# A change to a kernel

A Trainium2 kernel in Tile. Each change is traced through the code before it is run; then its result is given, and at the end why.

## The inputs

From the reference program:

~~~python
D_MODEL = 1024
BATCH = 1
SEQ = 1024
DEPTH = 1
HEAD_DIM = 64
HEADS_PER_GROUP = 4
DILATED_GROUPS = ((128, 1), (512, 4), (2048, 16))
N_GROUPS = len(DILATED_GROUPS)
N_ATTN_HEADS = N_GROUPS * HEADS_PER_GROUP
ATTN_WIDTH = N_ATTN_HEADS * HEAD_DIM
ATTN_OUT_WIDTH = HEADS_PER_GROUP * HEAD_DIM
ROT_DIM = HEAD_DIM // 4
ROPE_THETA = 500000.0
BLOCK = 128
POOL_WINDOWS = (2, 4, 8, 16)
POOL_GROUP_WIDTH = 128
POOL_WIDTH = len(POOL_WINDOWS) * POOL_GROUP_WIDTH
N_BRANCHES = 2
IN_WIDTH = 3 * ATTN_WIDTH + POOL_WIDTH + N_BRANCHES * D_MODEL
D_FF = 2816
RMS_EPS = 1e-6
kernel_name = "hybrid_dilated_attn_pool_macaron_block"
_drawn_inputs = setup_inputs
def setup_inputs(seed: int = 0) -> dict:
    key = jax.random.key(seed)
    ks = jax.random.split(key, 20)
    f32 = jnp.float32
    def nrm(k, shape, fan_in):
        return jax.random.normal(k, shape, f32) * (fan_in ** -0.5)
    def gain(k, shape):
        return 1.0 + 0.02 * jax.random.normal(k, shape, f32)
    L = DEPTH
    return {
        "x": jax.random.normal(ks[0], (BATCH, SEQ, D_MODEL), f32),
        "ffn1_norm": gain(ks[1], (L, D_MODEL)),
        "ffn1_w1": nrm(ks[2], (L, D_MODEL, D_FF), D_MODEL),
        "ffn1_w3": nrm(ks[3], (L, D_MODEL, D_FF), D_MODEL),
        "ffn1_w2": nrm(ks[4], (L, D_FF, D_MODEL), D_FF),
        "mix_norm": gain(ks[5], (L, D_MODEL)),
        "w_in": nrm(ks[6], (L, D_MODEL, IN_WIDTH), D_MODEL),
        "w_branch_attn": nrm(ks[7], (L, ATTN_OUT_WIDTH, D_MODEL), ATTN_OUT_WIDTH),
        "w_branch_pool": nrm(ks[8], (L, POOL_WIDTH, D_MODEL), POOL_WIDTH),
        "pool_w": nrm(ks[9], (L, len(POOL_WINDOWS), POOL_GROUP_WIDTH, POOL_GROUP_WIDTH), POOL_GROUP_WIDTH),
        "pool_scale": gain(ks[10], (L, POOL_WIDTH)),
        "w_out": nrm(ks[11], (L, D_MODEL, D_MODEL), D_MODEL),
        "ffn2_norm": gain(ks[12], (L, D_MODEL)),
        "ffn2_w1": nrm(ks[13], (L, D_MODEL, D_FF), D_MODEL),
        "ffn2_w3": nrm(ks[14], (L, D_MODEL, D_FF), D_MODEL),
        "ffn2_w2": nrm(ks[15], (L, D_FF, D_MODEL), D_FF),
        "final_norm": gain(ks[16], (D_MODEL,)),
    }
def setup_inputs(seed=0):
    import zlib
    import numpy as np
    out = dict(_drawn_inputs(seed))
    spreads = {}
    factors = {'ffn1_norm': 6.117,
     'mix_norm': 5.766,
     'pool_scale': 17.093,
     'ffn2_norm': 24.269,
     'final_norm': 8.19}
    for name, (base, spread) in spreads.items():
        noise = np.random.default_rng([zlib.crc32(name.encode()), seed]).standard_normal(out[name].shape)
        drawn = base * np.exp(spread * noise) if base else spread * noise
        out[name] = __import__('jax').numpy.asarray(drawn.astype(out[name].dtype))
    for name, factor in factors.items():
        out[name] = (out[name] * factor).astype(out[name].dtype)
    return out
~~~

## The kernel

This version passes the check below. Parts that the changes do not touch are left out, as marked.

~~~python
import math
from contextlib import ExitStack
import numpy as np
import concourse.bass as bass
import concourse.tile as tile
from concourse import mybir
from concourse._compat import with_exitstack
F32 = mybir.dt.float32
F32R = mybir.dt.float32r
AF = mybir.ActivationFunctionType
OP = mybir.AluOpType
AX = mybir.AxisListType
P = 128
S = 1024
D = 1024
NT = S // P
KT = D // P
DFF = 2816
NFT = DFF // P
EPS = 1e-6
HALF = 512
# ... lines 22 to 28 left out
RAW_BUFS = 7
TMP_BUFS = 3
RING = 4
# ... lines 32 to 38 left out
class Stream:
    def __init__(self, nc, pool):
        self.nc, self.pool = nc, pool
        self.pieces, self.tiles = [], {}
        self.depth = self.n_loaded = self.n_used = self.n_back = 0
    def load(self):
        while self.n_loaded < min(len(self.pieces), self.n_back + self.depth):
            j = self.n_loaded
            src, shape = self.pieces[j]
            t = self.pool.tile([P, 1024], F32, tag="raw", bufs=RAW_BUFS, name=f"raw{j}")
            n = math.prod(shape)
            v = t[:, :n]
            if len(shape) == 2:
                v = v.rearrange("p (a c) -> p a c", a=shape[0])
            self.nc.sync.dma_start(v, src)
            self.tiles[j] = v
            self.n_loaded += 1
    def get(self):
        j = self.n_used
        self.n_used += 1
        return self.tiles.pop(j)
    def back(self, n=1):
        self.n_back += n
        self.load()
class Weights:
    def __init__(self, nc, stream, pool, n):
        self.nc, self.stream, self.pool, self.n = nc, stream, pool, n
        self.ready = {}
        self.n_split = self.n_used = 0
        self.free, self.later = set(), []
    def fill(self):
        while self.n_split < W_BUFS:
            self._split(eng=(self.nc.vector, self.nc.gpsimd)[self.n_split % 2])
    def _tile(self, tag, j):
        return self.pool.tile([P, 1024], F32R, tag=tag, bufs=W_BUFS, name=f"{tag}{j}")
    def _split(self, eng=None, later=False):
# ... lines 75 to 78 left out
        raw = self.stream.get()
        n = raw.shape[1]
        hi, lo = self._tile("whi", j), self._tile("wlo", j)
        self.nc.scalar.activation(hi[:, :n], raw[:, :n], AF.Copy)
        eng = eng or self.nc.gpsimd
        def lower():
            step = 512 if eng is self.nc.gpsimd else n
            for c in range(0, n, step):
                c = slice(c, min(c + step, n))
                eng.tensor_tensor(lo[:, c], raw[:, c], hi[:, c].bitcast(F32), op=OP.subtract)
            self.stream.back()
        self.ready[j] = (hi, lo)
        self.n_split += 1
        if later:
            self.later.append(lower)
        else:
            lower()
    def get(self):
        j = self.n_used
        self.n_used += 1
        return self.ready.pop(j) + (j,)
    def done(self, *ws, eng=None, later=False):
        self.free.update(w[2] for w in ws)
        while self.n_split - W_BUFS in self.free:
            self._split(eng, later)
NPAIR = NFT // 2
PAIRS = [slice(j, min(j + 2, NPAIR)) for j in range(0, NPAIR, 2)]
class Product:
    def __init__(self, left, right, loads, drops, to):
        self.left, self.right, self.loads, self.drops, self.to = left, right, loads, drops, to
DOWN = [
# ... lines 110 to 119 stand in the diff
    rh, rl = hi_lo_r
    return ((lh, rh), (lh, rl), (ll, rh))
@with_exitstack
def tile_block(
    ctx: ExitStack,
    tc: tile.TileContext,
    x,
    x_t,
    ffn1_norm,
    mix_norm,
    ffn2_norm,
    final_norm,
    w1a,
    w3a,
    w2a,
# ... lines 135 to 150 left out
):
    nc = tc.nc
    ve, ac, gp, pe = nc.vector, nc.scalar, nc.gpsimd, nc.tensor
    def sbuf(name, side="left", bufs=1):
        return tc.tile_pool(name=name, bufs=bufs, side=side, reuse_waits="tile")
    consts = ctx.enter_context(sbuf("consts"))
    keep = ctx.enter_context(sbuf("keep", "right"))
    small = ctx.enter_context(sbuf("small", bufs=4))
    psum = ctx.enter_context(tc.tile_pool(name="psum", bufs=4, space=bass.MemoryType.PSUM))
    dram = ctx.enter_context(tc.tile_pool(name="dram", bufs=1, space=bass.MemoryType.DRAM))
    def bank(tag, name):
        return psum.tile([P, HALF], F32, tag=tag, name=name)
    def tmp(name):
        return keep.tile([P, 1024], F32, tag="tmp", bufs=TMP_BUFS, name=name)
    def row(name):
# ... lines 166 to 171 stand in the diff
    ve.memset(ones, 1.0)
    ve.memset(mhalf, -0.5)
    h = []
    def load_gain(src, name):
        t = keep.tile([P, D], F32, tag="gain", bufs=1, name=f"gain_{name}")
        nc.scalar.dma_start(t, src.to_broadcast([P, D]))
        return t
    raws = Stream(nc, keep)
    def ffn_pieces(w1, w3, w2):
        for j in range(NPAIR):
            for w in (w1, w3):
                raws.pieces += [(w[2 * j], (1024,)), (w[2 * j + 1], (1024,))]
        by = w2.rearrange("(j o p) c -> o p j c", o=2, p=P)
        for m in DOWN:
            for js in PAIRS:
                for k, n in m.loads:
                    raws.pieces.append((by[k][:, js, n * HALF:(n + 1) * HALF], (js.stop - js.start, HALF)))
    ffn_pieces(w1a, w3a, w2a)
    n_first = len(raws.pieces)
    pieces = []
    for u in range(HPAIRS * GROUPS):
        pieces.extend((w_qkv[u, j], 768) for j in range(4))
    gate_pieces = [((w_ga[d], 1024), (w_gb[d], 1024)) for d in range(KT)]
    pieces.extend(gate_pieces[0])
    pieces.extend((w_pin[g], 1024) for g in range(4))
    pieces.append((pool_w, 512))
    for d in range(KT):
        if d < KT - 1:
            pieces.extend(gate_pieces[d + 1])
        pieces.append((w_ab[d], 768))
        if d < KT - 2:
            pieces.append((w_o[d * P:(d + 1) * P, :], 1024))
    pieces.extend((w_o[d * P:(d + 1) * P, :], 1024) for d in range(KT - 2, KT))
    raws.pieces += [(p, (n,)) for p, n in pieces]
    ffn_pieces(w1b, w3b, w2b)
    def inv_rms(t, y, name):
        st = small.tile([P, 2], F32, tag="nst", name=f"nst_{name}{t}")
        ac.activation(y, h[t], AF.Square, accum_out=st[:, 0:1])
# ... lines 210 to 217 stand in the diff
    def transposed(t, y, b, name):
        p = bank("acc", f"nt_{name}{t}_{b}")
        pv = p.rearrange("p (k q) -> p k q", k=4)
        for k in range(4):
            kt = 4 * b + k
            pe.transpose(pv[:, k, :], y[:, kt * P:(kt + 1) * P], ident)
        return pv
    def norm_cols(t, y, name):
        for b in range(2):
            pv = transposed(t, y, b, name)
            hi = xhi[:, 4 * b:4 * b + 4, t * P:(t + 1) * P]
            lo = xlo[:, 4 * b:4 * b + 4, t * P:(t + 1) * P]
            ac.activation(hi, pv, AF.Copy)
            ve.tensor_tensor(lo, pv, hi.bitcast(F32), op=OP.subtract)
    def mm_cols(p, w, half, ks=range(KT)):
        cols = slice(half * HALF, (half + 1) * HALF)
        for k in ks:
# ... lines 235 to 255 stand in the diff
        def split(src, n):
            w = fp.tile([P, 2, HALF], F32R, tag="wc", bufs=4, name=f"wc_{name}{n}")
            ac.activation(w[:, 0], src, AF.Copy)
            n_lo[0] += 1
            eng = ve if n_lo[0] % 3 == 0 else gp
            eng.tensor_tensor(w[:, 1], src, w[:, 0].bitcast(F32), op=OP.subtract)
            return w
        def product(p, w, x, start=True):
            hi, lo = X[x]
            for k in range(4):
                r = slice(k * P, (k + 1) * P)
                for q, (a, b) in enumerate(three((w[:, 0, r], w[:, 1, r]), (hi[:, k, :], lo[:, k, :]))):
                    pe.matmul(p, a, b, start=(start and k == 0 and q == 0), stop=(k == 3 and q == 2),
                              skip_group_check=not start)
        class Quad:
            def __init__(self, j, which):
                self.n = f"{j}{'ab'[which]}"
                r0, r1 = raws.get(), raws.get()
                self.a = (r0[:, :HALF], r0[:, HALF:], r1[:, :HALF], r1[:, HALF:])
                self.bank = {}
            def run(self, m):
                a11, a12, a21, a22 = self.a
                n = self.n
                if m == 1:
                    src = a11
                elif m == 2:
                    src = a12
                elif m == 4:
                    src = a22
                elif m == 6:
                    self.s1 = half_tile("s", f"{n}1")
                    ve.tensor_tensor(self.s1, a21, a22, op=OP.add)
                    self.s2 = half_tile("s", f"{n}2")
                    ve.tensor_tensor(self.s2, self.s1, a11, op=OP.subtract)
                    src = self.s2
                elif m == 7:
                    src = half_tile("s", f"{n}3")
                    ve.tensor_tensor(src, a11, a21, op=OP.subtract)
                elif m == 5:
                    src = self.s1
                else:
                    src = half_tile("s", f"{n}4")
                    ve.tensor_tensor(src, a12, self.s2, op=OP.subtract)
                w = split(src, f"{n}{m}")
                x = {1: "b11", 2: "b21", 3: "b22", 4: "t4", 5: "t1", 6: "t2", 7: "t3"}[m]
                key = {1: "x", 2: "x", 5: "v", 3: "v"}.get(m, m)
                if m not in (2, 3):
                    self.bank[key] = bank("mm" if key in ("x", "v") else "acc", f"u_{name}{n}{m}")
                product(self.bank[key], w, x, start=m not in (2, 3))
# ... lines 305 to 311 stand in the diff
            def a(m):
                p = A.run(m)
                u2, u3, c22 = y[0][:, highs], y[1][:, lows], y[1][:, highs]
                if m == 1:
                    ac.activation(u2, p, AF.Copy)
                elif m == 6:
                    ve.tensor_tensor(u2, p, u2, op=OP.add)
                elif m == 2:
                    ac.activation(y[0][:, lows], p, AF.Silu)
                elif m == 7:
                    ve.tensor_tensor(u3, p, u2, op=OP.add)
                elif m == 5:
                    ve.tensor_tensor(c22, p, u3, op=OP.add)
                    ac.activation(c22, c22, AF.Silu)
                elif m == 4:
                    ve.scalar_tensor_tensor(u3, p, -1.0, u3, op0=OP.mult, op1=OP.add)
                    ac.activation(u3, u3, AF.Silu)
                else:
# ... lines 330 to 337 stand in the diff
                elif m == 6:
                    ve.tensor_tensor(u[2], p, u[2], op=OP.add)
                elif m == 2:
                    ve.tensor_tensor(y[0][:, lows], p, y[0][:, lows], op=OP.mult)
                elif m == 7:
                    u[3] = half_tile("u", f"{j}3")
                    ve.tensor_tensor(u[3], p, u[2], op=OP.add)
                elif m == 5:
                    c = half_tile("u", f"{j}4")
                    ve.tensor_tensor(c, p, u[3], op=OP.add)
                    ve.tensor_tensor(y[1][:, highs], y[1][:, highs], c, op=OP.mult)
                elif m == 4:
                    ve.scalar_tensor_tensor(u[3], p, -1.0, u[3], op0=OP.mult, op1=OP.add)
                    ve.tensor_tensor(y[1][:, lows], y[1][:, lows], u[3], op=OP.mult)
                else:
                    ve.tensor_tensor(u[2], p, u[2], op=OP.add)
                    ve.tensor_tensor(y[0][:, highs], y[0][:, highs], u[2], op=OP.mult)
            if first:
                a(1), b(1), a(2), b(2)
                for m in (6, 7, 5, 4, 3):
                    a(m)
                for m in (6, 7, 5, 4, 3):
                    b(m)
            else:
                for m in (1, 6, 2, 7, 5, 4, 3):
# ... lines 363 to 368 stand in the diff
            both = row(f"gb_{name}{j}")
            ve.tensor_tensor(both, y[0], y[1], op=OP.add)
            d = row(f"gd_{name}{j}")
            ve.tensor_tensor(d[:, lows], a21, a11, op=OP.subtract)
            ve.tensor_tensor(d[:, highs], a12, a22, op=OP.subtract)
            e = half_tile("u", f"{j}5")
            ve.tensor_tensor(e, a11, a22, op=OP.add)
            spill(2, a11)
            spill(3, a22)
            spill(0, e)
            spill(4, both[:, lows])
            spill(1, both[:, highs])
# ... lines 381 to 440 stand in the diff
    ac.activation(warm, mhalf, AF.Silu)
# ... lines 442 to 448 stand in the diff
    xraw = {}
    def load_x(half):
        for b in range(4):
            xraw[half, b] = h_tile(f"xraw{half}_{b}").rearrange("p (a c) -> p a c", a=2)
            nc.sync.dma_start(xraw[half, b], x_t[half, b])
    def rms_factor(half):
        sq = [spool.tile([P, 2, HALF], F32, name=f"squares{half}_{i}", tag="squares", bufs=2) for i in range(2)]
        for b in range(4):
            raw = xraw[half, b]
            s = sq[b > 0]
            gp.tensor_tensor(s[:, 0], raw[:, 0, :], raw[:, 0, :], op=OP.mult)
            ac.activation(s[:, 1], raw[:, 1, :], AF.Square)
            if b > 0:
                ve.tensor_tensor(sq[0], sq[0], s, op=OP.add)
        sq = sq[0]
        ve.tensor_tensor(sq[:, 0], sq[:, 0], sq[:, 1], op=OP.add)
        p = bank("acc", f"sum{half}")
# ... lines 466 to 468 left out
        ve.tensor_scalar(r[:, 0], p[:, 0:8:2], 1.0 / D, EPS, op0=OP.mult, op1=OP.add)
        gp.tensor_tensor(r[:, 1], r[:, 0], mhalf.to_broadcast([P, 4]), op=OP.pow)
        y = sq[:, 1]
        p = bank("acc", f"fac{half}")
        for j in range(4):
            c = slice(j * P, (j + 1) * P)
            ve.tensor_scalar(y[:, c], ident, r[:, 1, j:j + 1], None, op0=OP.mult)
            pe.matmul(p[:, c], ones, y[:, c], start=(j == 0), stop=(j == 3))
        ac.activation(factor[:, half * HALF:(half + 1) * HALF], p, AF.Copy)
    def normalize(half, k):
        v = xraw[half, k // 2][:, k % 2, :]
        ve.scalar_tensor_tensor(v, v, gain1[:, k:k + 1], factor[:, half * HALF:(half + 1) * HALF],
                                op0=OP.mult, op1=OP.mult)
        return v
    raws.depth = 2
    load_x(0)
    raws.load()
    load_x(1)
    raws.depth = 4
    raws.load()
    mix_gain = load_gain(mix_norm, "mix")
    rms_factor(0)
    for k in range(KT):
        v = normalize(0, k)
        put(X, "b11" if k < 4 else "b21", (k % 4,), v, (ve, gp)[k % 2])
    rms_factor(1)
    for k in range(4):
        k = (k,)
        c12, c22 = normalize(1, k[0]), normalize(1, k[0] + 4)
        c11, c21 = (xraw[0, i // 2][:, i % 2, :] for i in (k[0], k[0] + 4))
        put(X, "b22", k, c22, gp)
        ve.tensor_tensor(c11, c12, c11, op=OP.subtract)
        ve.tensor_tensor(c12, c22, c12, op=OP.subtract)
        put(X, "t1", k, c11, gp)
        put(X, "t3", k, c12, ve)
        ve.tensor_tensor(c22, c22, c11, op=OP.subtract)
        put(X, "t2", k, c22, ve)
# ... lines 506 to 534 stand in the diff
    W.fill()
    att_t = [
        tuple(keep.tile([P, S], F32R, tag="raw", bufs=RAW_BUFS, name=f"att{part}{hp}") for part in ("hi", "lo"))
        for hp in range(HPAIRS)
    ]
    gated, w_gate = {}, {}
    def gate(n, j):
        d, half = divmod(n, 2)
        if half == 0:
            w_gate[d, j] = W.get()
        w = w_gate[d, j]
        p = bank("mm", f"gate{n}_{j}")
        mm_cols(p, w, half)
        if half == 1:
            W.done(w)
        gated[n, j] = p
    def open_gate(n, j):
        if j == 0:
            gated[n] = tmp(f"gate{n}").rearrange("p (a c) -> p a c", a=2)
        ac.activation(gated[n][:, j, :], gated.pop((n, j)), AF.Sigmoid)
# ... lines 555 to 558 left out
    att = ExitStack()
    apool = att.enter_context(sbuf("apool"))
    a2 = att.enter_context(sbuf("a2", bufs=2))
    rope = keep.tile([P, GROUPS * NT, 32], F32, tag="gain", bufs=1, name="rope")
# ... lines 563 to 567 left out
    gp.memset(ring_lo[HD:].bitcast(F32), 0.0)
    units = [(hp, g) for hp in range(HPAIRS) for g in range(GROUPS)]
    steps = [(u, i) for u in range(len(units)) for i in range(NT)]
# ... lines 571 to 573 left out
    def qkv(s, part):
        u, i = steps[s]
        t0, step, _ = tokens(units[u][1], i)
        if part == 0:
            T[s] = {"pq": bank("mm", f"pq{s}")}
        if i == 0:
            uw.setdefault(u, []).append(W.get())
        p = T[s]["pq"][:, :384]
        cols = slice(t0, t0 + step * (P - 1) + 1, step)
        for j in range(2):
            k = 2 * part + j
            w = tuple(v[:, j * 384:(j + 1) * 384] for v in uw[u][part][:2])
            for q, (a, b) in enumerate(three((xhi[:, k, cols], xlo[:, k, cols]), w)):
                pe.matmul(p, a, b, start=(k == 0 and q == 0), stop=(k == KT - 1 and q == 2))
    def release(s, part):
        if s is not None and 0 <= s < len(steps) and steps[s][1] == NT - 1:
            W.done(uw[steps[s][0]][part], eng=(gp, ve, ve, gp)[part], later=part == 1)
    def rotate(s):
        u, i = steps[s]
        g = units[u][1]
        d = T[s]
        p = d.pop("pq")
        qk = a2.tile([P, 4, HD], F32, tag="qk", name=f"qk{s}")
        d["qk"] = qk
        ac.activation(qk, p[:, :256].rearrange("p (a c) -> p a c", a=4), AF.Copy)
        v = a2.tile([P, 2, P], F32R, tag="v", bufs=5, name=f"v{s}")
        d["v"] = v
        pv = p[:, 256:384]
        ac.activation(v[:, 0, :], pv, AF.Copy)
# ... lines 603 to 607 left out
        ve.tensor_tensor(rt[:, 0], qk[:, :, 0:16], cc, op=OP.mult)
        ve.tensor_tensor(rt[:, 1, :, 0:8], qk[:, :, 8:16], s1, op=OP.mult)
        ve.tensor_tensor(rt[:, 1, :, 8:16], qk[:, :, 0:8], s2, op=OP.mult)
        ve.tensor_tensor(qk[:, :, 0:16], rt[:, 0], rt[:, 1], op=OP.add)
        ve.tensor_tensor(v[:, 1, :], pv, v[:, 0, :].bitcast(F32), op=OP.subtract)
    def trans_qk(s):
        d = T[s]
        p = bank("acc", f"tq{s}")[:, :2 * P].rearrange("p (a c) -> p a c", a=2)
        qk = d.pop("qk").rearrange("p (a b) c -> p a (b c)", a=2)
        for a in range(2):
            pe.transpose(p[:, a, :], qk[:, a, :], ident)
        hi, lo = ring[:, :, s % RING, :], ring_lo[:, :, s % RING, :]
        heads = [slice(0, HD), slice(HD, P)]
        for a, r in enumerate(heads):
            ac.activation(hi[:HD, a:4:2, :], p[r], AF.Copy)
        ac.activation(hi[HD:, 2:4, :], hi[:HD, 2:4, :].bitcast(F32), AF.Copy)
        for a, r in enumerate(heads):
# ... lines 625 to 638 left out
        slots = [b % RING for b in bl]
# ... lines 640 to 679 left out
        ve.tensor_tensor(elo, p, ehi.bitcast(F32), op=OP.subtract)
        d["pt"] = (ehi, elo)
    def values(s):
# ... lines 683 to 687 left out
        t0, step, _ = tokens(g, i)
# ... lines 689 to 700 left out
    def where(s):
        u, i = steps[s]
        hp, g = units[u]
        t0, step, _ = tokens(g, i)
# ... lines 705 to 729 left out
    def add(s):
        hp, g, i, cols = where(s)
        if g == 0:
            return
        d = T[s]
        p, df = d.pop("o"), d.pop("df")
        own = own_rows(p)
        so = state[hp][:, 0:2, cols]
        un = a2.tile([P, 2, P], F32, tag="un", name=f"un{s}")
        gp.tensor_tensor(so, so, df[:, 0:1, :].to_broadcast([P, 2, P]), op=OP.mult)
        for r, src in own:
            ve.tensor_tensor(un[r], src, df[r, 1:2, :].to_broadcast([HD, 2, P]), op=OP.mult)
        gp.tensor_tensor(so if g == 1 else un, so, un, op=OP.add)
        d["un"] = un
# ... lines 744 to 747 left out
    def emit(s):
        hp, g, i, cols = where(s)
        if g == 2:
            un = T[s]["un"]
            gp.tensor_tensor(un[:, 0, :], un[:, 0, :], un[:, 1, :], op=OP.mult)
            hi, lo = (v[:, cols] for v in att_t[hp])
# ... lines 754 to 758 left out
    order = tc.manual_schedule()
# ... lines 760 to 821 left out
        src, sh = y, 1
# ... lines 823 to 857 left out
        return keep.tile([P, S], F32R, tag="raw", bufs=RAW_BUFS, name=f"mer{n}")
    last = 2 * KT - 1
    def merge(n):
# ... lines 861 to 868 left out
        for j, (k0, src) in enumerate(((0, att_of), (HPAIRS, y_of))):
            p = bank("mm", f"y{n}_{j}")
            kn = len(src)
            i = 0
            for k in range(kn):
                for a, b in three(
                    tuple(v[:, (k0 + k) * P:(k0 + k + 1) * P] for v in wab[:2]),
                    src[k],
                ):
                    pe.matmul(p, a, b, start=(i == 0), stop=(i == 3 * kn - 1))
                    i += 1
            ve.tensor_tensor(gt[:, j, :], gt[:, j, :], p, op=OP.mult)
        if half == 1:
            W.done(wab)
        gp.tensor_tensor(gt[:, 0, :], gt[:, 0, :], gt[:, 1, :], op=OP.add)
        m = merged_tile(n).rearrange("p (a c) -> p a c", a=2)
        ac.activation(m[:, 0], gt[:, 0, :], AF.Copy)
        gp.tensor_tensor(m[:, 1], gt[:, 0, :], m[:, 0].bitcast(F32), op=OP.subtract)
        merged[n] = m
    def project(ns, after=None):
        ops = []
        for n in ns:
            d = n // 2
            if n % 2 == 0:
                w_o_of[d] = W.get()
            ops.append((merged.pop(n), w_o_of[d]))
        project_with(ns, ops, after)
        if ns[0] % 2 == 1:
            W.done(*(w for _, w in ops))
    def project_with(ns, ops, after):
        half = ns[0] % 2
        end = 3 * len(ops) - 1
        for j in range(4):
            t = 4 * half + j
            for c in range(2):
                cs = slice(c * HALF, (c + 1) * HALF)
                p = bank("acc", f"wo{ns[0]}_{t}_{c}")
                i = 0
                for m, w in ops:
                    for a, b in three(
                        tuple(m[:, q, j * P:(j + 1) * P] for q in range(2)), tuple(v[:, cs] for v in w[:2])
# ... lines 910 to 912 left out
                ve.tensor_tensor(h[t][:, cs], p, h[t][:, cs], op=OP.add)
            if after is not None:
                after(t)
    def rows2(t):
        ys[t] = norm_rows(t, gain2, "n3")
    late_x = {}
    def cols2(t):
        X = late_x["x"]
        y = ys.pop(t)
        q = t % 4
        cols = (slice(None), slice(q * P, (q + 1) * P))
        pk0, pk1 = transposed(t, y, 0, "n3"), transposed(t, y, 1, "n3")
        if t < 4:
            if t % 2 == 0:
                late_x["c"] = tmp(f"c11_{t}").rearrange("p (a k q) -> p a k q", a=2, k=4)
            c11 = late_x[q] = late_x["c"][:, t % 2]
            ac.activation(c11, pk0, AF.Copy)
            put(X, "b11", cols, pk0, ve)
            put(X, "b21", cols, pk1, ve)
            return
        t1 = late_x.pop(q)
        c12 = row(f"c12_{t}").rearrange("p (a k q) -> p a k q", a=2, k=4)[:, 0]
        ac.activation(c12, pk0, AF.Copy)
        ve.tensor_tensor(t1, pk0, t1, op=OP.subtract)
        put(X, "t1", cols, t1, gp)
        put(X, "b22", cols, pk1, ve)
        t3 = c12
        ve.tensor_tensor(t3, pk1, c12, op=OP.subtract)
        put(X, "t3", cols, t3, gp)
        t2 = t1
        ve.tensor_tensor(t2, pk1, t1, op=OP.subtract)
        put(X, "t2", cols, t2, ve)
        hi, lo = (v[(slice(None),) + cols].bitcast(F32) for v in X["b21"])
        ve.tensor_tensor(t2, t2, hi, op=OP.subtract)
        gp.tensor_tensor(t2, t2, lo, op=OP.subtract)
        put(X, "t4", cols, t2, ve)
    def after_first(t):
        rows2(t)
    def after_second(t):
        if t > 4:
            cols2(t - 1)
        rows2(t)
    for n in range(last - 2):
        merge(n)
        if n > 0:
            project([n - 1])
        if n + 3 <= last:
            gates(n + 3)
    merge(last - 1)
    merge(last - 2)
    merge(last)
    project([last - 3, last - 1], after_first)
# ... lines 965 to 971 stand in the diff
        cols2(t)
    project([last - 2, last], after_second)
# ... lines 974 to 992 stand in the diff
        for j in range(2):
            c = slice(j * HALF, (j + 1) * HALF)
            ac.activation(y[:, c], h[t][:, c], AF.Square, accum_out=st[:, j:j + 1])
        ve.tensor_scalar(st[:, 0:1], st[:, 0:1], 1.0 / D, EPS, op0=OP.mult, op1=OP.add)
        ve.scalar_tensor_tensor(st[:, 2:3], st[:, 1:2], 1.0 / D, st[:, 0:1], op0=OP.mult, op1=OP.add)
        gp.tensor_tensor(st[:, 3:4], st[:, 2:3], mhalf, op=OP.pow)
        for j in range(2):
            c = slice(j * HALF, (j + 1) * HALF)
# ... lines 1001 to 1009 stand in the diff
    q, k = np.arange(P)[:, None], np.arange(P)[None, :]
    mask = np.zeros((P, 384), f)
    mask[:, 0:128] = np.where(k >= q, 0, NEG)
    mask[:, 128:256] = np.where(k <= q, 0, NEG)
    mask[:, 256:384] = np.where((k <= q) & ((q - k) % 2 == 0), 0, NEG)
    pos = np.arange(S, dtype=f)
    inv = (f(500000.0) ** (-np.arange(0, 16, 2, dtype=f) / f(16))).astype(f)
    ang = (pos[:, None] * inv[None, :]).astype(f)
    cos, sin = np.cos(ang).astype(f), np.sin(ang).astype(f)
    table = np.concatenate([cos, cos, -sin, sin], axis=1)
    rope = np.zeros((P, GROUPS * NT, 32), f)
    for g in range(GROUPS):
        for i in range(NT):
            t0, step, _ = tokens(g, i)
            rope[:, g * NT + i] = table[t0 + step * np.arange(P)]
    cnt = np.zeros((1, 4, 16), f)
    for g, w in enumerate(POOL_WINDOWS):
        cnt[0, g] = f(1) / np.minimum(np.arange(1, 17), w).astype(f)
    return {"c_ident": ident, "c_mask": mask, "c_rope": rope, "c_cnt": cnt}
def _by_columns(w, first, n):
    b = w[:, first:first + n * P].reshape(KT, P, n, P)
    return np.ascontiguousarray(b.transpose(2, 1, 0, 3)).reshape(n, P, KT * P)
def _layout(i):
    a = {k: np.asarray(v) for k, v in i.items()}
    o = {"x": a["x"][0]}
    o["x_t"] = o["x"].reshape(2, HALF, KT // 2, 2, P).transpose(0, 2, 4, 3, 1)
    o["ffn1_norm"] = a["ffn1_norm"].reshape(KT, P).T
    for n in ("mix_norm", "ffn2_norm"):
        o[n] = a[n].reshape(1, D)
    o["final_norm"] = a["final_norm"].reshape(1, D)
# ... lines 1040 to 1045 left out
    for hp in range(HPAIRS):
        for g in range(GROUPS):
            c = (4 * g + 2 * hp) * HD
            cols = np.concatenate([w[:, b + c:b + c + P] for b in (0, 768, 1536)], axis=1)
            rows = cols.reshape(KT, P, 384).transpose(1, 0, 2).reshape(P, 4, 768)
            qkv.append(rows.transpose(1, 0, 2))
    o["w_qkv"] = np.stack(qkv)
    o["w_pin"] = _by_columns(w, 2304, 4)
    o["w_ga"] = _by_columns(w, 2816, KT)
    o["w_gb"] = _by_columns(w, 2816 + D, KT)
    ab = np.concatenate([a["w_branch_attn"][0], a["w_branch_pool"][0]], axis=0)
    o["w_ab"] = np.ascontiguousarray(ab.reshape(6, P, KT, P).transpose(2, 1, 0, 3)).reshape(KT, P, 768)
# ... lines 1058 to 1066 left out
def kernel(**inputs):
# ... lines 1068 to 1072 left out
    for name in _ORDER:
        v = np.ascontiguousarray(given[name])
        arrays[f"in_{name}_dram"] = v
        args.append(nc.dram_tensor(f"in_{name}_dram", v.shape, mybir.dt.from_np(v.dtype), kind="ExternalInput").ap())
    args.append(nc.dram_tensor("out_0_dram", (S, D), F32, kind="ExternalOutput").ap())
# ... lines 1078 to 1080 left out
    return r.results[0]["out_0_dram"].reshape(1, S, D)
~~~

## The check

Each version is built for the chip and then run in the instruction-level simulator with its race detector on. The run must end, and the outputs must be finite and agree with the reference within bounds. A version can fail by a data race, a semaphore race, a deadlock, NaN or inf, wrong values, a read of memory that it has not written, or a refusal by the build. The simulator fills memory that was never written with NaN and refuses most reads of bytes that still belong to an earlier tile. Tile gives a tile its slot at its first write; tiles of one tag take their slots in the order in which the code first writes them, while other ready work may be reordered; a deadlock over slots is found when the kernel is built. The race detector takes semaphore waits and drains, with what follows from them, as order. Queue order serves between TensorE's matmuls and transposes, except in the row-tile case below; on another engine it does not order a compute instruction's write after an earlier compute instruction's read, whatever the distance. It also counts as data races, when nothing orders them, two engines on one PSUM bank and 32-partition quadrant, reads included; two matmuls from different row tiles of one tiling mode into one bank and quadrant; and two Pool instructions in which different Q7 cores both read or both write the same 16 partitions, the cores being counted from each operand's start partition. A wait on an engine's compute instruction covers its earlier compute instructions. Most reads of SBUF or PSUM bytes last written under another tensor's name are refused, padding included.

## Change 1, to the kernel above

~~~diff
--- before.py
+++ after.py
@@ -110,10 +110,10 @@
     Product(2, ((0, 1), (1, 1), OP.subtract), [(0, 1), (1, 1)], [(0, 1)], [((0, 1), 1), ((1, 1), 1)]),
     Product(4, ((1, 1),), [], [], [((0, 0), -1), ((0, 1), 1)]),
     Product(0, ((0, 0), (1, 1), OP.add), [(0, 0)], [(1, 1)], [((0, 0), 1), ((1, 1), 1)]),
-    Product(1, ((0, 0),), [], [], [((1, 0), 1), ((1, 1), -1)]),
     Product(3, ((1, 0), (0, 0), OP.subtract), [(1, 0)], [(0, 0)], [((0, 0), 1), ((1, 0), 1)]),
     Product(6, ((1, 0), (1, 1), OP.add), [(1, 1)], [(1, 0), (1, 1)], [((0, 0), 1)]),
-    Product(5, ((0, 0), (0, 1), OP.add), [(0, 0), (0, 1)], [(0, 0), (0, 1)], [((1, 1), 1)]),
+    Product(1, ((0, 0),), [(0, 0)], [], [((1, 0), 1), ((1, 1), -1)]),
+    Product(5, ((0, 0), (0, 1), OP.add), [(0, 1)], [(0, 0), (0, 1)], [((1, 1), 1)]),
 ]
 def three(hi_lo_l, hi_lo_r):
     lh, ll = hi_lo_l
@@ -166,6 +166,7 @@
         return keep.tile([P, 1024], F32, tag="raw", bufs=RAW_BUFS, name=name)
     def h_tile(name):
         return keep.tile([P, D], F32, tag="h", bufs=NT, name=name)
+    consts.tile([P, 8], F32, name="pad")
     ident = consts.tile([P, P], F32, name="ident")
     ones = consts.tile([P, P], F32, name="ones")
     mhalf = consts.tile([P, 1], F32, name="mhalf")
@@ -210,8 +211,8 @@
         ve.tensor_scalar(st[:, 0:1], st[:, 0:1], 1.0 / D, EPS, op0=OP.mult, op1=OP.add)
         gp.tensor_tensor(st[:, 1:2], st[:, 0:1], mhalf, op=OP.pow)
         return st[:, 1:2]
-    def norm_rows(t, gain, name):
-        y = row(f"hn_{name}{t}")
+    def norm_rows(t, gain, name, alloc=row):
+        y = alloc(f"hn_{name}{t}")
         r = inv_rms(t, y, name)
         ve.scalar_tensor_tensor(y, h[t], r, gain, op0=OP.mult, op1=OP.mult)
         return y
@@ -235,21 +236,17 @@
             r = slice(k * P, (k + 1) * P)
             for q, (a, b) in enumerate(three(tuple(v[:, r] for v in w[:2]), (xhi[:, k, cols], xlo[:, k, cols]))):
                 pe.matmul(p, a, b, start=(k == 0 and q == 0), stop=(k == KT - 1 and q == 2))
-    SUMS = ("b11", "b21", "b22", "t1", "t2", "t3", "t4")
-    def sums_of_x(pool, name):
+    SUMS = ("t1", "t4", "b22", "t3", "t2", "b21", "b11")
+    def sums_of_x(pool, name, order):
         return {
             s: tuple(pool.tile([P, 4, HALF], F32R, name=f"x{part}_{s}_{name}") for part in ("hi", "lo"))
-            for s in SUMS
+            for s in order
         }
     def put(X, what, cols, src, eng):
         hi, lo = (v[(slice(None),) + cols] for v in X[what])
         ac.activation(hi, src, AF.Copy)
         eng.tensor_tensor(lo, src, hi.bitcast(F32), op=OP.subtract)
-    def up(name, X, fp):
-        sums = [
-            [dram.tile([P, js.stop - js.start, HALF], F32, name=f"gs_{name}{m}_{js.start}") for js in PAIRS]
-            for m in range(7)
-        ]
+    def up(name, X, fp, sums, at_end):
         def half_tile(tag, n):
             return fp.tile([P, HALF], F32, tag=tag, bufs=4, name=f"{tag}_{name}{n}")
         n_lo = [0]
@@ -305,7 +302,7 @@
                 if m == 3:
                     raws.back(2)
                 return self.bank[key]
-        def pair(j, first):
+        def pair(j, first, last):
             y = [tmp(f"y_{name}{j}_{i}") for i in range(2)]
             lows, highs = slice(0, HALF), slice(HALF, S)
             A, B = Quad(j, 0), Quad(j, 1)
@@ -330,8 +327,11 @@
                     ve.tensor_tensor(u2, p, u2, op=OP.add)
                     ac.activation(u2, u2, AF.Silu)
             u = {}
+            then = []
             def b(m):
                 p = B.run(m)
+                if last and m == 3:
+                    then.append(at_end(half_tile))
                 if m == 1:
                     u[2] = half_tile("u", f"{j}2")
                     ac.activation(u[2], p, AF.Copy)
@@ -363,6 +363,8 @@
                     a(m)
                 for m in (1, 6, 2, 7, 5, 4, 3):
                     b(m)
+            for f in then:
+                f()
             a11, a21, a12, a22 = (y[0][:, lows], y[0][:, highs], y[1][:, lows], y[1][:, highs])
             def spill(m, src):
                 nc.sync.dma_start(sums[m][j // 2][:, j % 2, :], src)
@@ -381,60 +383,109 @@
             spill(6, d[:, highs])
             spill(5, d[:, lows])
         for j in range(NPAIR):
-            pair(j, j == 0)
-        return sums
-    def down(name, sums, dp, after_product):
-        held = {}
-        n_lo = [0]
-        def split(side, src, n, size):
+            pair(j, j == 0, j == NPAIR - 1)
+    def spilled(name):
+        return [
+            [dram.tile([P, js.stop - js.start, HALF], F32, name=f"gs_{name}{m}_{js.start}") for js in PAIRS]
+            for m in range(7)
+        ]
+    class Down:
+        def __init__(self, name, sums, dp):
+            self.name, self.sums, self.dp = name, sums, dp
+            self.steps = [(m, s) for m in range(len(DOWN)) for s in range(len(PAIRS))]
+            self.held, self.g, self.ops, self.banks = {}, {}, {}, {}
+            self.n_lo = 0
+            self.half_tile = None
+        def size(self, i):
+            js = PAIRS[self.steps[i][1]]
+            return js.stop - js.start
+        def load(self, i, alloc=tmp):
+            m, s = self.steps[i]
+            g = alloc(f"g_{self.name}{i}").rearrange("p (a c) -> p a c", a=2)[:, :self.size(i)]
+            nc.sync.dma_start(g, self.sums[DOWN[m].left][s])
+            self.g[i] = g
+        def split(self, side, srcs, n):
             hi, lo = (
-                dp.tile([P, 2, HALF], F32R, tag=f"{side}{part}", bufs=2, name=f"{side}{part}_{name}{n}")
+                self.dp.tile([P, 2, HALF], F32R, tag=f"{side}{part}", bufs=3, name=f"{side}{part}_{self.name}{n}")
                 for part in ("hi", "lo")
             )
-            n_lo[0] += 1
-            ac.activation(hi[:, :size], src, AF.Copy)
-            eng = gp if n_lo[0] % 4 == 0 else ve
-            for c in range(size if eng is gp else 1):
-                c = slice(c, c + 1) if eng is gp else slice(0, size)
-                eng.tensor_tensor(lo[:, c], src[:, c], hi[:, c].bitcast(F32), op=OP.subtract)
+            self.n_lo += 1
+            whole = len(srcs) == 1 and srcs[0].shape[1] > 1
+            eng = gp if self.n_lo % 4 == 0 else ve
+            at = 0
+            for src in srcs:
+                n = src.shape[1]
+                c = slice(at, at + n)
+                ac.activation(hi[:, c], src, AF.Copy)
+                for q in range(n if eng is gp else 1):
+                    o = slice(q, q + 1) if eng is gp else slice(0, n)
+                    d = slice(at + o.start, at + o.stop)
+                    eng.tensor_tensor(lo[:, d], src[:, o], hi[:, d].bitcast(F32), op=OP.subtract)
+                at += n
             return hi, lo
-        def begin(m, s, js):
+        def begin(self, i):
+            m, s = self.steps[i]
             pr = DOWN[m]
-            size = js.stop - js.start
-            n = f"{m}_{s}"
-            g = tmp(f"g_{name}{n}").rearrange("p (a c) -> p a c", a=2)[:, :size]
-            nc.sync.dma_start(g, sums[pr.left][s])
+            size = self.size(i)
             for kn in pr.loads:
-                held[kn, s] = raws.get()
+                self.held[kn, s] = raws.get()
             if len(pr.right) == 1:
-                src = held[pr.right[0], s]
+                srcs = [self.held[pr.right[0], s]]
             else:
                 x, y, op = pr.right
-                src = dp.tile([P, 2, HALF], F32, tag="ws", bufs=1, name=f"ws_{name}{n}")[:, :size]
-                ve.tensor_tensor(src, held[x, s], held[y, s], op=op)
-            w = split("b", src, n, size)
+                srcs = []
+                for a in range(size):
+                    t = self.half_tile("s", f"w{i}_{a}").rearrange("p (a c) -> p a c", a=1)
+                    ve.tensor_tensor(t, self.held[x, s][:, a:a + 1], self.held[y, s][:, a:a + 1], op=op)
+                    srcs.append(t)
+            w = self.split("b", srcs, i)
             for kn in pr.drops:
-                del held[kn, s]
+                del self.held[kn, s]
             raws.back(len(pr.drops))
-            return split("a", g, n, size), w
-        for m, pr in enumerate(DOWN):
-            ps = [bank(("mm", "acc")[m % 2], f"d_{name}{m}_{t}") for t in range(4)]
-            for s, js in enumerate(PAIRS):
-                a, w = begin(m, s, js)
-                size = js.stop - js.start
-                for i in range(size):
+            self.ops[i] = (self.split("a", [self.g.pop(i)], i), w)
+        def multiply(self, i, t):
+            m, s = self.steps[i]
+            if m not in self.banks:
+                self.banks[m] = [bank(("mm", "acc")[m % 2], f"d_{self.name}{m}_{q}") for q in range(4)]
+            (a, w), size = self.ops[i], self.size(i)
+            ts = slice(t * P, (t + 1) * P)
+            for j in range(size):
+                first, last = s == 0 and j == 0, s == len(PAIRS) - 1 and j == size - 1
+                for q, (l, r) in enumerate(three(tuple(v[:, j, ts] for v in a), tuple(v[:, j, :] for v in w))):
+                    pe.matmul(self.banks[m][t], l, r, start=(first and q == 0), stop=(last and q == 2))
+        def add(self, m, t):
+            for (th, n), sign in DOWN[m].to:
+                hs = h[4 * th + t][:, n * HALF:(n + 1) * HALF]
+                ve.scalar_tensor_tensor(hs, self.banks[m][t], 0.5 * sign, hs, op0=OP.mult, op1=OP.add)
+        def run(self, pool, after):
+            def half_tile(tag, n):
+                return pool.tile([P, HALF], F32, tag=tag, bufs=4, name=f"{tag}_{self.name}{n}")
+            self.half_tile = half_tile
+            self.load(2)
+            n = len(self.steps)
+            done = []
+            for i, (m, s) in enumerate(self.steps):
+                if i < n - 2:
                     for t in range(4):
-                        ts = slice(t * P, (t + 1) * P)
-                        first, last = s == 0 and i == 0, s == len(PAIRS) - 1 and i == size - 1
-                        for q, (l, r) in enumerate(three(
-                            tuple(v[:, i, ts] for v in a), tuple(v[:, i, :] for v in w)
-                        )):
-                            pe.matmul(ps[t], l, r, start=(first and q == 0), stop=(last and q == 2))
-            for t in range(4):
-                for (th, n), sign in pr.to:
-                    hs = h[4 * th + t][:, n * HALF:(n + 1) * HALF]
-                    ve.scalar_tensor_tensor(hs, ps[t], 0.5 * sign, hs, op0=OP.mult, op1=OP.add)
-                after_product(m, t)
+                        self.multiply(i, t)
+                if i == n - 1:
+                    for t in range(4):
+                        self.multiply(i - 1, t)
+                        self.multiply(i, t)
+                        self.add(m, t)
+                        after(m, t)
+                if done:
+                    self.add(*done[0])
+                    after(*done.pop(0))
+                if s == len(PAIRS) - 1:
+                    done = [(m, t) for t in range(4)]
+                self.ops.pop(i - 1, None)
+                if m == len(DOWN) - 1:
+                    raws.depth = max(3, len(PAIRS) + 1 - s)
+                if i + 3 < n:
+                    self.load(i + 3)
+                if i + 2 < n:
+                    self.begin(i + 2)
     ys = {}
     gain1 = consts.tile([P, KT], F32, name="gain1")
     warm = consts.tile([P, 1], F32, name="warm")
@@ -442,7 +493,7 @@
     nc.scalar.dma_start(gain1, ffn1_norm)
     nc.scalar.dma_start(ident, c_ident)
     scope = ExitStack()
-    X = sums_of_x(scope.enter_context(sbuf("x1")), "f1")
+    X = sums_of_x(scope.enter_context(sbuf("x1")), "f1", SUMS)
     start = ExitStack()
     spool = start.enter_context(sbuf("start", "right"))
     factor = spool.tile([P, S], F32, name="factor")
@@ -506,29 +557,48 @@
         ve.tensor_tensor(c21, c22, c21, op=OP.subtract)
         put(X, "t4", k, c21, gp)
     start.close()
+    sums = spilled("f1")
+    mid, dstack = ExitStack(), ExitStack()
+    x_parts, down = [], []
+    def begin_down1(half_tile):
+        scope.close()
+        mpool = mid.enter_context(sbuf("mid"))
+        x_parts.extend(mpool.tile([P, KT, S], F32R, name=f"x{part}") for part in ("hi", "lo"))
+        return begin_down("f1", half_tile)
+    def begin_down(name, half_tile):
+        d = Down(name, sums, dstack.enter_context(sbuf(f"down_{name}")))
+        down.append(d)
+        d.half_tile = half_tile
+        d.load(0)
+        d.begin(0)
+        def then():
+            d.load(1, row)
+            d.begin(1)
+        return then
+    raws.depth = 4
     with sbuf("up1", "right") as fp:
-        sums = up("f1", X, fp)
-    scope.close()
+        up("f1", X, fp, sums, begin_down1)
     for t in range(NT):
         h.append(h_tile(f"h{t}"))
         nc.scalar.dma_start(h[t], x[t * P:(t + 1) * P, :])
     raws.depth = RAW_BUFS
-    mid = ExitStack()
-    mpool = mid.enter_context(sbuf("mid"))
-    xhi = mpool.tile([P, KT, S], F32R, name="xhi")
-    xlo = mpool.tile([P, KT, S], F32R, name="xlo")
-    def after1(m, t):
-        if m == 5:
-            ys[t] = norm_rows(t, mix_gain, "n2")
-            if t > 0:
-                norm_cols(t - 1, ys.pop(t - 1), "n2")
-            if t == 3:
-                norm_cols(t, ys.pop(t), "n2")
-        elif m == 6:
-            ys[4 + t] = norm_rows(4 + t, mix_gain, "n2")
-    with sbuf("down1", "right") as dp:
+    xhi, xlo = x_parts
+    with sbuf("steps1", "right") as pool:
+        def own_row(n):
+            return pool.tile([P, D], F32, tag="row", bufs=2, name=n)
+        def after1(m, t):
+            if m == len(DOWN) - 3:
+                ys[t] = norm_rows(t, mix_gain, "n2", own_row)
+                if t > 0:
+                    norm_cols(t - 1, ys.pop(t - 1), "n2")
+            elif m == len(DOWN) - 2 and t == 0:
+                norm_cols(3, ys.pop(3), "n2")
+            elif m == len(DOWN) - 1:
+                ys[4 + t] = norm_rows(4 + t, mix_gain, "n2")
         raws.load()
-        down("f1", sums, dp, after1)
+        with tc.manual_schedule():
+            down.pop().run(pool, after1)
+    dstack.close()
     raws.depth = 3
     wsplit = ExitStack()
     W = Weights(nc, raws, wsplit.enter_context(sbuf("wsplit", "right")), len(pieces))
@@ -965,7 +1035,7 @@
     late_stack.close()
     mid.close()
     scope = ExitStack()
-    late_x["x"] = X = sums_of_x(scope.enter_context(sbuf("x2")), "f2")
+    late_x["x"] = X = sums_of_x(scope.enter_context(sbuf("x2")), "f2", SUMS[::-1])
     raws.depth = 2
     raws.load()
     for t in range(4):
@@ -974,19 +1044,25 @@
     cols2(NT - 1)
     wsplit.close()
     raws.depth = 4
+    sums = spilled("f2")
+    def begin_down2(half_tile):
+        scope.close()
+        return begin_down("f2", half_tile)
     with sbuf("up2", "right") as fp:
         raws.load()
-        sums = up("f2", X, fp)
-    scope.close()
+        up("f2", X, fp, sums, begin_down2)
     raws.depth = RAW_BUFS
     final_gain = load_gain(final_norm, "final")
+    def own_row(n):
+        return pool.tile([P, D], F32, tag="row", bufs=2, name=n)
     def after2(m, t):
-        if m < 5:
+        if m != len(DOWN) - 3 and m != len(DOWN) - 1:
             return
-        t += 4 * (m - 5)
+        if m == len(DOWN) - 1:
+            t += 4
         rows = slice(t * P, (t + 1) * P)
         if t < NT - 1:
-            nc.sync.dma_start(out[rows, :], norm_rows(t, final_gain, "n4"))
+            nc.sync.dma_start(out[rows, :], norm_rows(t, final_gain, "n4", own_row if t < 4 else row))
             return
         y = row("hn_last")
         st = small.tile([P, 4], F32, tag="nlast", name="nst_last")
@@ -1001,9 +1077,11 @@
             ve.scalar_tensor_tensor(y[:, c], h[t][:, c], st[:, 3:4], final_gain[:, c],
                                     op0=OP.mult, op1=OP.mult)
             (nc.sync if j == 0 else nc.scalar).dma_start(out[rows, c], y[:, c])
-    with sbuf("down2", "right") as dp:
+    with sbuf("steps2", "right") as pool:
         raws.load()
-        down("f2", sums, dp, after2)
+        with tc.manual_schedule():
+            down.pop().run(pool, after2)
+    dstack.close()
 def _constants():
     f = np.float32
     ident = np.eye(P, dtype=f)
~~~

### Trace

1. Inventory.
 - `DOWN`: product 1 moves to index 5 and reloads (0,0). Product 5 then loads only (0,1).
 - `pad`: 32 bytes per partition in `consts`.
 - `norm_rows`: takes an allocator.
 - `SUMS` and `sums_of_x`: the order of the X tiles changes.
 - `up`: `sums` comes from outside, and `at_end` is called in the last `b(3)`.
 - `Down`: replaces `down`. Operand tags get `bufs=3`, sums go to tag "s", additions are deferred by a product, and `raws.depth` ramps down.
 - First caller: `mid` and `down_f1` are opened early, and the run sits in `tc.manual_schedule()` with its own rows.
 - Second caller: the same with `down_f2` and `steps2`. `after2` follows the new indices.

2. Stream order. `NPAIR = 11`, so `PAIRS` has 6 entries, the last of size 1. Loads per s are 2,0,1,1,1,1,1 = 7 and drops are 1,0,1,1,2,0,2 = 7. `ffn_pieces` walks `DOWN` as `begin` does, so every `raws.get()` meets the intended piece. The holdings peak at 6 kept plus 1 new = 7 = `RAW_BUFS`, for example at product 0, s=5. In P5, begin s=0 needs piece 37 of the phase and n_back 30 + 7 = 37 are loaded. No KeyError arises. The seven products and their signs are unchanged, and (0,0) dropped in P3 is loaded again for P1, so the values stay right.

3. The last pair. `B.run(3)` calls `raws.back(2)`: n_back 44, n_loaded 48. `begin(0)` gets pieces 44 and 45 and returns one; `begin(1)` gets 46 and 47 and returns one. Live "raw" tiles are then four pieces, `g_1`, `gb` and `gd`, seven in all. Tag tmp holds two y tiles and `g_0`, three in all. `sums[2][0]` and `sums[2][1]` were spilled by pairs 0 to 3, so the DRAM reads have writers. Closed.

4. Space under the closed X. x1 is 14 × 8 KiB = 112 KiB. mid is 64 KiB and down is 4 tags × 3 × 4 KiB = 48 KiB, together 112 KiB. Down lies over t2, b21 and b11, whose last readers are products 6, 2 and 1, emitted before `at_end`. For f2 the reversed order puts b11, b21 and t2 at the bottom, where down_f2 begins. During up the growth is only the 32-byte pad. During the steps, the right side has 8 KiB of rows and 8 KiB of "s" halves beside 112 KiB, less than up's 32 KiB. Space closes.

5. Operand slots. At trip i, ops i, i+1 and the new i+2 are live, against `bufs=3`. At i=39, `begin(41)` runs; at i=40 nothing is multiplied; at i=41 both 40 and 41 are multiplied, and `pop(i - 1)` has removed only 39 by then. `split` on a size-1 step writes and reads `[:, :1]` only. Closed.

6. PSUM banks, first trips. Tag by m is `("mm", "acc")[m % 2]`: 0 mm, 1 acc, 2 mm, 3 acc, 4 mm, 5 acc, 6 mm. Each tag has 4 banks. At i=5, `done` receives (0,0..3). At i=6..9, after each multiply of product 1, one addition frees an mm bank, and product 2 takes mm at i=12. Without further users this closes.

7. Are there further users? `len(DOWN)` is 7, so `after1` acts at m=4, m=5 with t=0, and m=6. Its call `norm_cols(t - 1, ys.pop(t - 1), "n2")` reaches `p = bank("acc", f"nt_{name}{t}_{b}")`. Middle trips:
 - i=30 (m=5, s=0): `self.banks[5]` takes four acc tiles, and `multiply` writes all four. Then `add(4,0)` and the row for t=0.
 - i=31 (m=5, s=1): `multiply` again, then `add(4,1)` and `after1(4,1)`, which calls `norm_cols(0)`. Its transpose first writes a fifth acc tile.
 All four acc slots belong to product 5, whose accumulation runs to i=35. The first is released only after `add(5,0)` at i=36.

8. Could another slot serve that transpose? `add(4,t)` frees mm banks, another tag. In the old code the rows were normed at m==5, an acc product, right after its own additions; at t=1 two acc banks were free. Now index 4 is an mm product and the next one fills acc. The transpose at i=31 therefore waits for `add(5,0)`, which needs the matmuls of i=32..35, written after that transpose on the same TensorE stream.

9. Does order bind? `with tc.manual_schedule():` encloses the run. If it keeps written order, as its name says, TensorE stands at the transpose and the later matmuls never issue: a cycle. If ready work might still move, those matmuls could pass, `add(5,0)` would run (its h tile is `h[4]`, independent of the waiting columns), and the cycle would dissolve. The uses at lines 760 to 821 that would show its semantics are left out. The two-ahead `begin` and deferred `add` are hand pipelining, which suggests kept order.

10. The end of f1's raw tag. At i=39, s=3 gives depth 4; `begin(41)` returns two, so 42 phase pieces are back and 46 loaded: four live. At i=41, `after1(6,t)` writes four `row` tiles, eight in total against 7 slots. ys[7] then waits for a piece that `W.fill()` consumes after the block. That is a second place where kept order can stall, though later than step 7, and code past the block might still be scheduled freely.

11. The second run. `after2` calls no `norm_cols`, so acc is not contended there. Rows 0..3 use `own_row` from the `pool` bound by `steps2` and go out by DMA. `final_gain` is loaded before use. At m=6, no stream pieces remain, so `row` has slots.

12. Races and legality. Pool instructions read only SBUF (`src` from held, g or half tiles), with no PSUM operand. The addition reads PSUM on VectorE with one PSUM input. Each bank has one group opened by `start` at s=0, j=0, q=0, so no other group clears its bits. Closed.

13. Weighing. The first fault met is step 7: a fifth acc tile demanded while four open accumulations hold the tag, released only by later work on the same engine. With the order kept this is a slot cycle found when the kernel is built. Step 10 would come after it. The remaining doubt is whether the manual block allows reordering; with that freedom the values are right and the version would pass. The forecast is a deadlock.

Verdict before the run: it deadlocks (chance of passing: 22 in 100).

### Result

The version deadlocked.

~~~text
DeadlockException: Deadlock detected!
Tile rope_5291 (needed by I-5292, InstDMACopy from kernel.py::633) is waiting for a slot of tag 'gain' of pool 'keep' (bufs=1); all of that tag's slots are held by gain_mix_125.
Tile g_f136_4909 (needed by I-4910, InstDMACopy from kernel.py::405) is waiting for a slot of tag 'tmp' of pool 'keep' (bufs=3); all of that tag's slots are held by g_f133_4743, g_f134_4798, g_f135_4854.
Tile nt_n20_0_4784 (needed by I-4785, InstMatmult from kernel.py::224) is waiting for a slot of tag 'acc' of pool 'psum' (bufs=4); all of that tag's slots are held by d_f15_0_4708, d_f15_1_4709, d_f15_2_4710, d_f15_3_4711.
If the tiles on a line above must be live at the same time, raise bufs= for their tag or give some of them another tag.
  line 1156, in kernel: with tile.TileContext(nc) as tc:
~~~

## Trying a fix

Step 7: `nt_n20_0` is its fifth acc tile, and `d_f15_0` to `d_f15_3` are product 5's banks. Columns 0 to 2 need the mm banks that `add(4,t)` frees; column 3 keeps acc. Step 10's count, four rows plus four pieces, needs one piece fewer.

~~~diff
--- before.py
+++ after.py
@@ -217,6 +217,6 @@
         ve.scalar_tensor_tensor(y, h[t], r, gain, op0=OP.mult, op1=OP.mult)
         return y
-    def transposed(t, y, b, name):
-        p = bank("acc", f"nt_{name}{t}_{b}")
+    def transposed(t, y, b, name, tag="acc"):
+        p = bank(tag, f"nt_{name}{t}_{b}")
         pv = p.rearrange("p (k q) -> p k q", k=4)
         for k in range(4):
@@ -224,7 +224,7 @@
             pe.transpose(pv[:, k, :], y[:, kt * P:(kt + 1) * P], ident)
         return pv
-    def norm_cols(t, y, name):
+    def norm_cols(t, y, name, tag="acc"):
         for b in range(2):
-            pv = transposed(t, y, b, name)
+            pv = transposed(t, y, b, name, tag)
             hi = xhi[:, 4 * b:4 * b + 4, t * P:(t + 1) * P]
             lo = xlo[:, 4 * b:4 * b + 4, t * P:(t + 1) * P]
@@ -482,5 +482,5 @@
                 self.ops.pop(i - 1, None)
                 if m == len(DOWN) - 1:
-                    raws.depth = max(3, len(PAIRS) + 1 - s)
+                    raws.depth = max(3, len(PAIRS) - s)
                 if i + 3 < n:
                     self.load(i + 3)
@@ -591,5 +591,5 @@
                 ys[t] = norm_rows(t, mix_gain, "n2", own_row)
                 if t > 0:
-                    norm_cols(t - 1, ys.pop(t - 1), "n2")
+                    norm_cols(t - 1, ys.pop(t - 1), "n2", "mm")
             elif m == len(DOWN) - 2 and t == 0:
                 norm_cols(3, ys.pop(3), "n2")
~~~

At i=31 two mm banks are free, and product 6 takes mm only at i=36. There `add(5,0)` frees an acc bank for column 3, whose second half can reuse it. With the lower depth, 45 pieces are loaded for 42 returned: three pieces plus four rows fill the seven raw slots, and product 6 still finds its pieces loaded. The remaining risk is kept order meeting left-out code after the block. Chance of passing: 77 in 100.

The patched version passed the check.

The run confirms that the build gets past the slot cycle and the values hold; the patched version was not run on a chip. The "mm" hunks cure the fault. The `raws.depth` hunk was not tested alone, so "needs one piece fewer" is a need that neither run shows. It gives up one piece of prefetch during f1's last product. Product 6's mm banks now also follow the readers of the transposes.

## Why change 1 failed

In a block that keeps written order, a tile's slot must be freed, on whatever engine, by work that does not depend on anything written, inside the block, after the instruction that waits on that instruction's own engine. That the block keeps this order is inferred from the message, since the scheduler is not printed. Before the change, the additions stood directly before the norming, inside the same acc product and with no next product begun, so each callback drew on banks that had just been freed.

The other two lines of the message are likely downstream: the load waits for `begin(33)`, written after the blocked `norm_cols(0)`, and the mix gain is still needed by later rows.

On a chip. The build stops while the instructions are being ordered, so no program exists and nothing reaches a chip.

The trace in hindsight. Step 7 decided it, and step 8 named why the earlier placement was safe.

Step 9 left kept order inside `tc.manual_schedule()` open and rested on its name; the result bears it out by inference, since the later matmuls did not pass the transpose. The claim that free reordering would have passed is not run.

Step 10's count of eight raw tiles against seven slots holds for the failing version, but need not be a second deadlock, as the step itself allowed: work after the block, likely `W.fill()`, can free a slot. The patched version lowers the count to seven, so its run does not test that stall.

Step 11's "At m=6, no stream pieces remain" is too early: the last two pieces come back with `begin(41)` at i=39. Its conclusion stands, since the four `row` tiles are first written at i=41.

To carry over. When additions are deferred behind the next product in a kept-order block, list at each callback which product holds every PSUM tag. Check that any new tile there draws on a slot that is free, or that is freed by work that does not wait, by data or by kept order on its own engine, for the waiting instruction or for anything written after it in the block on the waiting engine. Here the tag just drained had such slots, and the one that the running product filled had none.
